# A change to a kernel

A Trainium2 kernel in raw Bass. Each change is traced through the code before it is run; then its result is given, and at the end why.

## The inputs

From the reference program:

~~~python
D_MODEL = 2048
BATCH = 1
SEQ = 256
DEPTH = 1
N_HEADS = 16
HEAD_DIM = 128
ATTN_WIDTH = N_HEADS * HEAD_DIM
MOBA_BLOCK = 256
MOBA_TOPK = 3
Q_CHUNK = 64
CONV_WIDTH = 1024
CONV_KERNEL = 31
D_FF = 5632
LN_EPS = 1e-5
DN_ALPHA = (2 * DEPTH) ** 0.25
DN_BETA = (8 * DEPTH) ** -0.25
IN_SPLITS = [ATTN_WIDTH, ATTN_WIDTH, ATTN_WIDTH, 2 * CONV_WIDTH, D_MODEL, D_MODEL]
IN_COLS = sum(IN_SPLITS)
kernel_name = "moba_conformer_gated_hybrid_deepnorm"
_drawn_inputs = setup_inputs
def setup_inputs(seed: int = 0) -> dict:
    key = jax.random.key(seed)
    ks = jax.random.split(key, 24)
    f32 = jnp.float32
    nrm = lambda k, shape, s: jax.random.normal(k, shape, f32) * s
    gain = lambda k, n: 1.0 + nrm(k, (DEPTH, n), 0.02)
    bias = lambda k, n: nrm(k, (DEPTH, n), 0.02)
    return {
        "x": jax.random.normal(ks[0], (BATCH, SEQ, D_MODEL), f32),
        "ln1_g": gain(ks[1], D_MODEL), "ln1_b": bias(ks[2], D_MODEL),
        "ffn1_wg": nrm(ks[3], (DEPTH, D_MODEL, D_FF), D_MODEL ** -0.5),
        "ffn1_wu": nrm(ks[4], (DEPTH, D_MODEL, D_FF), D_MODEL ** -0.5),
        "ffn1_wd": nrm(ks[5], (DEPTH, D_FF, D_MODEL), DN_BETA * D_FF ** -0.5),
        "w_in": nrm(ks[6], (DEPTH, D_MODEL, IN_COLS), D_MODEL ** -0.5),
        "conv_dw": nrm(ks[7], (DEPTH, CONV_KERNEL, 1, CONV_WIDTH), CONV_KERNEL ** -0.5),
        "conv_db": bias(ks[8], CONV_WIDTH),
        "conv_ln_g": gain(ks[9], CONV_WIDTH), "conv_ln_b": bias(ks[10], CONV_WIDTH),
        "w_conv_out": nrm(ks[11], (DEPTH, CONV_WIDTH, D_MODEL), DN_BETA * CONV_WIDTH ** -0.5),
        "w_attn_out": nrm(ks[12], (DEPTH, ATTN_WIDTH, D_MODEL), DN_BETA * ATTN_WIDTH ** -0.5),
        "w_out": nrm(ks[13], (DEPTH, D_MODEL, D_MODEL), DN_BETA * D_MODEL ** -0.5),
        "ln2_g": gain(ks[14], D_MODEL), "ln2_b": bias(ks[15], D_MODEL),
        "ffn2_wg": nrm(ks[16], (DEPTH, D_MODEL, D_FF), D_MODEL ** -0.5),
        "ffn2_wu": nrm(ks[17], (DEPTH, D_MODEL, D_FF), D_MODEL ** -0.5),
        "ffn2_wd": nrm(ks[18], (DEPTH, D_FF, D_MODEL), DN_BETA * D_FF ** -0.5),
        "ln3_g": gain(ks[19], D_MODEL), "ln3_b": bias(ks[20], D_MODEL),
    }
def setup_inputs(seed=0):
    import zlib
    import numpy as np
    out = dict(_drawn_inputs(seed))
    spreads = {}
    factors = {'ln1_g': 2.681,
     'ln1_b': 2.69,
     'conv_db': 8.0,
     'conv_ln_g': 160.699,
     'conv_ln_b': 168.867,
     'ln2_g': 2.757,
     'ln2_b': 2.718,
     'ln3_g': 24.644,
     'ln3_b': 24.365}
    for name, (base, spread) in spreads.items():
        noise = np.random.default_rng([zlib.crc32(name.encode()), seed]).standard_normal(out[name].shape)
        drawn = base * np.exp(spread * noise) if base else spread * noise
        out[name] = __import__('jax').numpy.asarray(drawn.astype(out[name].dtype))
    for name, factor in factors.items():
        out[name] = (out[name] * factor).astype(out[name].dtype)
    return out
~~~

## The kernel

This version passes the check below. Parts that the changes do not touch are left out, as marked.

~~~python
from contextlib import ExitStack
import numpy as np
import concourse.bass as bass
from concourse import mybir
F32 = mybir.dt.float32
F32R = mybir.dt.float32r
ACT = mybir.ActivationFunctionType
ALU = mybir.AluOpType
AX_X = mybir.AxisListType.X
P = 128
D = 2048
T = 256
TT = T // P
FF = 5632
H = 16
DH = 128
CC = 1024
TAPS = 31
PAD = TAPS - 1
EPS = 1e-5
ALPHA = 2.0 ** 0.25
SCALE = DH ** -0.5
COLS = 512
UK = 2
# ... lines 25 to 29 left out
KD = D // P
UD = KD // UK
KF = FF // P
UF = KF // UK
KC = CC // P
UC = KC // UK
NFF = FF // COLS
ND = D // COLS
BLK = COLS // P
HG = 4
NG = H // HG
# ... lines 41 to 47 left out
MIX_SLOTS = 8
# ... lines 49 to 83 left out
BLOCK_CHUNKS = tuple((Q_COL + g * COLS, K_COL + g * COLS, V_COL + g * COLS) for g in range(NG)) + (
    (GA_COL + 2 * COLS, GA_COL, GA_COL + COLS), (GA_COL + 3 * COLS, GC_COL, GC_COL + COLS))
BLOCKS = len(BLOCK_CHUNKS)
GATE_CHUNKS = (GC_COL + 2 * COLS, GC_COL + 3 * COLS)
GATES = len(GATE_CHUNKS)
LAST_COLS = (slice(0, 2 * COLS), slice(2 * COLS, 3 * COLS), slice(3 * COLS, D))
# ... lines 90 to 96 stand in the diff
    return 2 <= b < NFF
def rows_of(b):
    if b == 1:
        return {"D3": (0, 0), "D4": (0, 1)}
    if b == NFF - 1:
        return {"D1": (b - 2, 2), "D2": (b - 2, 3), "D3": (b - 1, 2), "D4": (b - 1, 3)}
    return {"D1": (b - 2, 2), "D2": (b - 2, 3), "D3": (b - 1, 0), "D4": (b - 1, 1)}
class Groups:
    def __init__(self):
        self.at, self.first, self.load_at, self.row_no, self.sum_no, self.tail = {}, {}, {}, {}, {}, []
# ... lines 107 to 109 left out
        for f in range(2):
# ... lines 111 to 119 left out
            for b in range(1, NFF):
# ... lines 121 to 123 left out
                for g, name in enumerate(groups):
# ... lines 125 to 141 left out
            for g, (j, c) in enumerate(TAIL):
# ... lines 143 to 150 left out
    def mixing(self, n, sums):
        self.begin["mix"] = (n, len(self.order))
        self.first["conv"] = n
        for c, col in enumerate(CONV_CHUNKS):
# ... lines 155 to 159 left out
        for m, name in enumerate(PAIR):
# ... lines 161 to 169 left out
        for g, (q_col, k_col, v_col) in enumerate(BLOCK_CHUNKS):
            self.number("mix", g, True)
            for m, name in enumerate(MIXING if g else FIRST_MIXING):
# ... lines 173 to 178 left out
            for name in MIXING_SUMS if g <= NG else MIXING_SUMS[:1] + MIXING_SUMS[2:]:
# ... lines 180 to 184 left out
        for c, col in enumerate(GATE_CHUNKS):
# ... lines 186 to 193 left out
    def slots(self):
        where, wait, count, seen = [], [], [], [0] * MIX_SLOTS
# ... lines 196 to 223 left out
        return where, wait, count
# ... lines 225 to 257 left out
def segments():
    attn_out = Segment(None, UD, 1, ND)
    conv_out = Segment(attn_out, ND * UC, ND, 1)
    mix_out = Segment(conv_out, UD, 1, ND)
    return attn_out, conv_out, mix_out
def build(nc, stream, groups, xT, x, ln, conv_ln, conv_w, conv_b, consts, out):
    attn_out, conv_out, mix_out = segments()
# ... lines 265 to 268 left out
    bounce = nc.dram_tensor("bounce", (TT, QD, STEP, QD, BLK, STEP), F32, kind="Internal").ap()
    k_bounce = nc.dram_tensor("k_bounce", (QD, STEP, QD, TT, BLK, STEP), F32, kind="Internal").ap()
    q_bounce = nc.dram_tensor("q_bounce", (QD, STEP, QD, TT, BLK, STEP), F32, kind="Internal").ap()
    kept = nc.dram_tensor("kept", (P, TT, D), F32, kind="Internal").ap()
    heads_out = nc.dram_tensor("heads_out", (NG, P, HG, T), F32, kind="Internal").ap()
    ctx = ExitStack()
    with ctx:
        base = -(-nc.sbuf_base // 64) * 64
        top = [base]
        def place(name, shape, dt=F32, at=None):
            size = 4 * int(np.prod(shape[1:]))
            if at is None:
                at = top[0]
                top[0] += -(-size // 32) * 32
            return nc.alloc_sbuf_tensor_at(name, shape, dt, offset=at)
# ... lines 284 to 290 left out
        res_at = top[0]
        res = place("res", [P, TT, D])
        x_at = top[0]
        top[0] = hid_end = x_at + 8 * KD * T + 8 * KF * T
        at = [x_at]
# ... lines 296 to 304 left out
        hT_hi = ffn("hT_hi", [P, 2 * BLK, T], F32R)
        hT_lo = ffn("hT_lo", [P, 2 * BLK, T], F32R)
# ... lines 307 to 312 left out
        h_sq = place("h_sq", [P, TT, QD, BLK, STEP], at=c_at)
        zeros = place("zeros", [P, COLS], F32R, at=c_at)
        assert at[0] <= hid_end
        act_at = top[0]
        act_sb = place("act_sb", [P, TT, COLS])
        h_in = place("h_in", [P, TT, QD, BLK, STEP], at=act_at)
# ... lines 319 to 328 left out
        x_stage = place("x_stage", [P, KD, T], at=h_at)
        ln_gb = {0: place("ln1_gb", [P, 2, D], at=more_at)}
        ln_gb[2] = ln_gb[0]
        oT = place("oT", [P, H, T], at=h_at)
        oT_lo = place("oT_lo", [P, H, T], F32R, at=h_at)
        oT_hi = place("oT_hi", [P, H, T], F32R, at=more_at)
        at = [c_at - 4 * GW]
# ... lines 336 to 340 left out
        ch = mix("ch", [P, KC, PAD + T])
        alibi = mix("alibi", [P, SC + H])
        cw = mix("cw", [P, KC * TAPS + KC])
        stats = mix("stats", [P, TT, ND, 6])
        assert at[0] <= hid_end
        at = [res_at]
        qT = mix("qT", [P, HG, T])
        kT = mix("kT", [P, QD, TT, BLK, STEP])
        pr_at = at[0]
# ... lines 350 to 355 stand in the diff
        k_sb = place("k_sb", [P, TT, COLS], at=pr_at)
        q_sq = place("q_sq", [P, QD, TT, BLK, STEP], at=pr_at)
        gate_q = place("gate_q", [P, TT, COLS], at=res_at + 4 * HG * T)
        s_hi_at = x_at + 4 * S1 * 2 * GK * P
        s_lo_at = raw_F_at + 4 * S1 * 2 * GK * P
# ... lines 361 to 363 left out
        cT_hi = place("cT_hi", [P, KC, T], F32R, at=x_at)
        cT_lo = place("cT_lo", [P, KC, T], F32R, at=x_at + 4 * KC * T)
# ... lines 366 to 369 left out
        def sem(name):
            return ctx.enter_context(nc.semaphore(name))
# ... lines 372 to 391 left out
        t3_first = sem("t3_first")
        t3b_ready = sem("t3b_ready")
        t3a_ready = sem("t3a_ready")
        t4a_ready = sem("t4a_ready")
        t4b_ready = sem("t4b_ready")
# ... lines 397 to 402 stand in the diff
        o_loaded = sem("o_loaded")
        seeded = sem("seeded")
        emptied = sem("emptied")
        x_hi = sem("x_hi")
        x_lo = sem("x_lo")
# ... lines 408 to 434 left out
        ch_ready = sem("ch_ready")
        conv_step = sem("conv_step")
# ... lines 437 to 459 left out
        b_convt = b_heads + NG
# ... lines 461 to 466 left out
        t_convo = t_heads + TH * NG
# ... lines 468 to 472 left out
        def wait_lo(engine, n):
            if n < PARTED:
                engine.wait_ge(part_lo, max(h for h, part in enumerate(PARTS) if part[0] == n) + 1)
# ... lines 476 to 483 left out
        def first_sums(f, b):
            return fulls(f, b) - 16 * (1 + min(b, NG) if f == "mix" else 1 + NG if f else 0)
# ... lines 486 to 523 left out
        def last_hidden(tensor, t):
            n = BLK * ((NFF - 1) % 2)
            return tensor[:, n:n + BLK, t * P:(t + 1) * P]
        def by_step(tensor, b, t):
            n = BLK * (b % 2)
            return tensor[:, n:n + BLK, t * P:(t + 1) * P].rearrange("p b (a n) -> p a b n", a=QD)
# ... lines 530 to 534 left out
        def _(sp):
            def load(seg, i, j):
                v = seg.before(i, j, RAW)
                if v is not None:
                    sp.wait_ge(lo_ready, v)
                src = stream[bass.ds(seg.unit(i, j), 1)].rearrange("a p n -> p (a n)")
                sp.dma_start(raw[:, seg.raw(j)], src).then_inc(raw_loaded[seg.raw(j)], 16)
            def loads(seg, first=0):
                with sp.Fori(first, seg.iters) as i:
# ... lines 544 to 548 left out
            def load_gb(n, dst):
                for k in range(2):
                    sp.dma_start(dst[:, k], ln[2 * n + k:2 * n + k + 1].to_broadcast([P, D])).then_inc(gb_loaded, 16)
            def load_group(k):
                if slot_wait[k] is not None:
                    wait_lo(sp, slot_wait[k])
                sp.dma_start(g_raw[slot_of[k]][:].rearrange("p k n -> p (k n)"), groups[k]).then_inc(
                    g_loaded[slot_of[k]], 16)
            def load_part(h):
                k, first, last = PARTS[h]
                sp.dma_start(g_raw[slot_of[k]][:, first:last].rearrange("p k n -> p (k n)"),
# ... lines 560 to 564 left out
            sp.dma_start(x_stage[:, 0:2], xT[:, 0:2]).then_inc(x_loaded[0], 16)
            for h in (0, 1, 2, 3):
                load_part(h)
            sp.dma_start(x_stage[:, 2:4], xT[:, 2:4]).then_inc(x_loaded[1], 16)
            load_part(4)
            load_part(5)
            sp.dma_start(x_stage[:, 4:8], xT[:, 4:8]).then_inc(x_loaded[2], 16)
            load_part(6)
            load_part(7)
            sp.dma_start(x_stage[:, 8:16], xT[:, 8:16]).then_inc(x_loaded[3], 16)
# ... lines 575 to 578 left out
            sp.dma_start(ident[:], consts[:, 0:P]).then_inc(ident_loaded, 16)
            load_ffn(0, 6, G.load_at[0, 1, "ga"])
            sp.dma_start(res[:], x).then_inc(res_loaded, 16)
            load_ffn(0, G.load_at[0, 1, "ga"], KM)
            def slot_free(last, x):
                wait_lo(sp, G.freed[max(k for k in range(last) if slot_of[k] == x)])
# ... lines 585 to 587 left out
            def load_mixing(first, last):
                for k in range(first, last):
                    if k in G.behind_ffn:
                        sp.wait_ge(g_used, NM)
                    if k in G.behind_norm:
                        sp.wait_ge(ln_ready, 8)
# ... lines 594 to 596 left out
            sp.dma_start(alibi[:], consts[:, P:P + SC + H]).then_inc(alibi_loaded, 16)
            sp.dma_start(cw[:, 0:KC * TAPS], conv_w).then_inc(cw_loaded, 16)
            sp.dma_start(cw[:, KC * TAPS:], conv_b).then_inc(cw_loaded, 16)
# ... lines 600 to 603 left out
            sp.wait_ge(o_stored, 16 * NG)
            for g in range(NG):
                sp.dma_start(oT[:, HG * g:HG * (g + 1)], heads_out[g]).then_inc(o_loaded, 16)
# ... lines 607 to 609 left out
            for j in range(attn_out.n):
                load(attn_out, 0, j)
            sp.wait_ge(g_used, N1)
            for k in range(2):
                sp.dma_start(cgb[:, k], conv_ln[k:k + 1].to_broadcast([P, CC])).then_inc(cgb_loaded, 16)
# ... lines 615 to 621 stand in the diff
            sp.dma_start(res[:, 1], kept[:, 1]).then_inc(res_loaded, 16)
            load_once(mix_out)
            for j in range(mix_out.n):
                load(mix_out, 1, j)
            sp.wait_ge(tr_full, t_ln2)
# ... lines 627 to 630 left out
            sp.wait_ge(unit_used, mix_out.unit(ND - 1, 0))
            sp.wait_ge(lo_ready, mix_out.unit(ND - 1, UD))
            for k in range(K1 + 2, K1 + 4):
                load_group(k)
            sp.wait_ge(unit_used, mix_out.unit(ND - 1, UD))
# ... lines 636 to 640 left out
            for n, (t, cols) in enumerate(pieces):
                sp.wait_ge(ln_ready, 18 + n + 1)
                sp.dma_start(out[t * P:(t + 1) * P, cols], res[:, t, cols]).then_inc(stored, 16)
            sp.wait_ge(stored, 16 * len(pieces))
        @block.scalar
        def _(act):
            def hi(seg, i, *units):
                for j in units:
                    v = seg.before(i, j, SPLIT)
                    if v is not None:
                        act.wait_ge(unit_used, v)
                    elif j % 2 == 0:
                        act.wait_ge(g_used, max(n for n in range(N1) if n % RING == seg.split(j) // 2) + 1)
                    act.wait_ge(raw_loaded[seg.raw(j)], seg.loaded(i, j))
                    act.activation(w_hi[:, seg.split(j)], raw[:, seg.raw(j)], ACT.Copy).then_inc(hi_ready, 1)
# ... lines 656 to 660 left out
            def block_hi(dst, bank, filled):
                act.wait_ge(tr_full, filled)
                act.activation(dst, tb[:, bank].rearrange("p (b n) -> p b n", b=BLK), ACT.Copy).then_inc(lhs_hi, 1)
            def after_norm(t0, b0, ahead):
# ... lines 665 to 667 left out
                def keep_raw(n):
                    t, p = NORM_ORDER[n]
                    act.wait_ge(lhs_lo, b0 + n + 1)
                    act.activation(raw_F[:, (S2, S3)[t], GK * p:GK * (p + 1)],
                                   tb[:, 2 * t + p % 2].rearrange("p (b n) -> p b n", b=BLK), ACT.Copy).then_inc(s_raw, 1)
# ... lines 673 to 689 left out
            def g_split(n, source):
                if n >= RING:
                    act.wait_ge(g_used, n - RING + 1)
                if N1 <= n < N1 + RING:
                    act.wait_ge(unit_used, max(u for u in range(mix_out.unit(ND - 1, UD)) if (u + SPLIT0) % SPLIT // 2 == n % RING) + 1)
                act.activation(g_hi[:, n % RING], source[:], ACT.Copy).then_inc(g_hi_ready, 1)
# ... lines 696 to 703 left out
            def hidden_hi(f, b):
                for t in range(TT):
                    act.wait_ge(hid_in[t], 16 * QD * (trips(f, b) + 1))
                    act.activation(by_step(hT_hi, b, t), h_in[:, t], ACT.Copy).then_inc(h_hi, 1)
            def factors_hi(f):
                for n, s_n in enumerate((S1, S3, S2, S4)):
                    act.wait_ge(s_made, 4 * factors(f) + n + 1)
                    act.activation(xF_hi[:, s_n], raw_F[:, s_n], ACT.Copy).then_inc(x_hi, 1)
# ... lines 712 to 727 left out
            def seed(f, b, name):
# ... lines 729 to 742 left out
                for t, bank in enumerate(row_banks(b, name)):
                    act.activation(bank, res[:, t, c * COLS:(c + 1) * COLS], ACT.Copy,
                                   scale=1.0 if j else ALPHA).then_inc(seeded, 1)
            def empty(f, b, name):
                j, c = rows_of(b)[name]
                act.wait_ge(g_used, G.at[f, b, name] + 1)
                for t, bank in enumerate(row_banks(b, name)):
                    act.activation(res[:, t, c * COLS:(c + 1) * COLS], bank, ACT.Copy).then_inc(emptied, 1)
            def fork(f, b, dst, src, behind):
                act.wait_ge(g_used, G.at[f, b, behind] + 1)
                act.activation(dst, src, ACT.Copy).then_inc(forked, 1)
# ... lines 754 to 828 left out
            def hidden_hi_last(f):
                for t in range(TT):
                    act.wait_ge(h_turned, TT * f + t + 1)
                    act.activation(last_hidden(hT_hi, t), last_turn(t), ACT.Copy).then_inc(h_hi, 1)
            def seed_last(f, first, last):
                for c, t in TAIL_SEEDS[first:last]:
                    act.activation(tail_bank(c, t), res[:, t, c * COLS:(c + 1) * COLS], ACT.Copy).then_inc(tail_seeded, 1)
            def tail(f):
# ... lines 837 to 857 left out
                if f == 0:
                    act.wait_ge(var_ready, 1)
                    for c in (2, 3):
                        act.activation(res[:, 0, c * COLS:(c + 1) * COLS], tail_bank(c, 0), ACT.Copy).then_inc(tail_out, 1)
# ... lines 862 to 870 left out
            def part_split(h):
                k, first, last = PARTS[h]
                act.wait_ge(part_loaded[h], 16)
                act.activation(g_hi[:, k, first:last], g_raw[slot_of[k]][:, first:last], ACT.Copy).then_inc(part_hi, 1)
            def quarter_hi(p):
                act.wait_ge(x_loaded[3], 16)
                for t in range(TT):
                    act.activation(piece(p, t)[0], x_stage[:, GK * p:GK * (p + 1), t * P:(t + 1) * P],
                                   ACT.Copy).then_inc(x_hi, 1)
            for q, blocks in enumerate((slice(0, 2), slice(2, 4), slice(4, 8))):
                act.wait_ge(x_loaded[q], 16)
                act.activation(xF_hi[:, A11:A21 + 1, blocks], x_stage[:, blocks].rearrange("p k (t n) -> p t k n", t=TT),
                               ACT.Copy).then_inc(x_hi, 1)
# ... lines 884 to 899 left out
            def conv_block(n):
                for t in range(TT):
                    act.wait_ge(tr_full, t_conv + 2 * n + t + 1)
                    act.activation(ch[:, BLK * n:BLK * (n + 1), PAD + t * P:PAD + (t + 1) * P],
                                   tb[:, t].rearrange("p (b n) -> p b n", b=BLK), ACT.Copy).then_inc(ch_ready, 1)
# ... lines 905 to 908 left out
            def keys_out(g, t):
                act.wait_ge(g_used, mix_used(g, ("P2b", "P4b")[t]))
                act.activation(k_sb[:, t], acc[:, (BY, BX)[t]], ACT.Copy if g < NG else ACT.Sigmoid).then_inc(k_out, 1)
            def queries_out(g):
# ... lines 913 to 915 left out
                for t in range(TT):
                    if g < NG:
                        act.activation(act_sb[:, t], tb[:, 2 + t], ACT.Copy).then_inc(q_out, 1)
                    else:
                        act.activation(gate_q[:, t], tb[:, 2 + t], ACT.Sigmoid).then_inc(q_out, 1)
            def queries_turned(g):
                act.wait_ge(q_loaded, 16 * QD * (g + 1))
                if g:
                    act.wait_ge(o_stored, 16 * g)
                for t in range(TT):
                    act.activation(qT[:, :, t * P:(t + 1) * P].rearrange("p b (a n) -> p a b n", a=QD), q_sq[:, :, t],
                                   ACT.Copy).then_inc(qT_ready, 1)
# ... lines 928 to 934 left out
            def weights_turned(g, pair):
                for h in (2 * pair, 2 * pair + 1):
                    act.wait_ge(tr_full, turned(g) + HG + h + 1)
                    act.activation(pT[:, h], tb[:, h % 2, 0:SC], ACT.Copy).then_inc(pT_ready, 1)
            def heads_done(g, pair):
                act.wait_ge(tr_full, turned(g) + 2 * HG + pair + 1)
                act.activation(o_sb[:, 2 * pair:2 * pair + 2], tb[:, pair].rearrange("p (h n) -> p h n", h=2),
                               ACT.Copy).then_inc(o_ready, 1)
# ... lines 943 to 973 left out
            def mixing_block(g):
                f = "mix"
                heads = 0 < g <= NG
# ... lines 977 to 1006 left out
                if g > NG:
# ... lines 1008 to 1046 left out
            def heads_hi(g):
                act.wait_ge(o_loaded, 16 * NG)
                four = slice(HG * g, HG * (g + 1))
                act.activation(oT_hi[:, four], oT[:, four], ACT.Copy).then_inc(lhs_hi, 1)
# ... lines 1051 to 1055 left out
            split_conv(6)
            factors_hi("mix")
            split_conv(7)
            conv_gate(0)
            conv_pair()
# ... lines 1061 to 1066 stand in the diff
            pair_out(sig_c[:, 0, 1], acc[:, BX], mix_used(BLOCKS - 1, "P4b"), k_out)
            split_gate(2)
            for t in range(TT):
                pair_out(sig_a[:, ND - 1, t], tb[:, 2 + t], mix_used(BLOCKS - 1, "Q4"), q_out)
            split_gate(3)
            act.wait_ge(v_out, evicted(BLOCKS - 1))
# ... lines 1073 to 1089 stand in the diff
                act.activation(ct[:, t], ct[:, t], ACT.Silu).then_inc(silu_ready, 1)
            hi(attn_out, 3, 4, 5)
            for t in range(TT):
                for half in range(2):
                    block_hi(cT_hi[:, BLK * half:BLK * (half + 1), t * P:(t + 1) * P], 2 * t + half,
                             t_convt + 2 * t + half + 1)
            hi(attn_out, 3, 6, 7)
            def merged_hi(c):
                for t in range(TT):
                    block_hi(oT_hi[:, BLK * c:BLK * (c + 1), t * P:(t + 1) * P], 2 * (c % 2) + t,
                             t_merge + 2 * c + t + 1)
            hi(conv_out, 0, *range(12))
            merged_hi(0)
            hi(conv_out, 0, 12, 13, 14, 15)
            merged_hi(1)
            hi(mix_out, 0, 0, 1, 2, 3)
            merged_hi(2)
            hi(mix_out, 0, 4, 5, 6, 7)
            merged_hi(3)
            with act.Fori(1, ND) as i:
                hi(mix_out, i, *range(UD))
# ... lines 1111 to 1118 left out
        def _(dve):
# ... lines 1120 to 1132 left out
            def block_lo(dst, hi_part, bank, done):
                dve.wait_ge(lhs_hi, done)
                dve.tensor_tensor(dst, tb[:, bank].rearrange("p (b n) -> p b n", b=BLK), f32(hi_part),
# ... lines 1136 to 1144 left out
            def loaded(k):
                dve.wait_ge(g_loaded[slot_of[k]], 16 * (slot_count[k] - sum(slot_of[h] == slot_of[k] for h in range(PARTED))))
            def add(out, a, b):
                dve.tensor_tensor(out[:], a[:], b[:], ALU.add).then_inc(t_ready, 1)
# ... lines 1149 to 1154 left out
            def gate_rows(f, b, between=None):
# ... lines 1156 to 1168 left out
                for t in range(TT):
                    dve.wait_ge(multiplied, TT * ups(f, b) + TT)
                    dve.transpose(h_sq[:, t].rearrange("p c b n -> p b c n"),
                                  act_sb[:, t].rearrange("p (b c n) -> p b c n", b=BLK, c=QD)).then_inc(squared, 1)
# ... lines 1173 to 1328 left out
            def add_rows(t, cols, seg, i, uses):
                tile_full(seg, i, 0, seg.n - 1, t)
                dve.scalar_tensor_tensor(out=res[:, t, cols], in0=res[:, t, cols], scalar=ALPHA, in1=acc[:, t],
                                         op0=ALU.mult, op1=ALU.add).then_inc(acc_out[0], 1)
# ... lines 1333 to 1335 left out
            def finish_stats(t, last, groups):
# ... lines 1337 to 1339 left out
                dve.tensor_scalar(var_eps[:, t], mv[:, t, 1:2], EPS, None, ALU.add).then_inc(var_ready, 1)
# ... lines 1341 to 1354 left out
            def scaled(t, pieces, gb, marks):
                for p, mark in zip(pieces, marks):
                    cols = slice(p * COLS, (p + 1) * COLS)
                    dve.wait_ge(ln_step, mark)
                    dve.scalar_tensor_tensor(out=res[:, t, cols], in0=act_sb[:, p % 2], scalar=rstd[:, t],
                                             in1=gb[:, 1, cols], op0=ALU.mult, op1=ALU.add).then_inc(ln_ready, 1)
# ... lines 1361 to 1420 left out
            for q, blocks in enumerate((slice(0, 2), slice(2, 4), slice(4, 8))):
# ... lines 1422 to 1488 left out
                    dve.tensor_tensor(act_sb[:, t], act_sb[:, t], acc[:, 2 + t], ALU.mult).then_inc(acc_out[1], 1)
            def tap(m):
                for n, tiles in enumerate(TAP_ROUNDS):
                    if m < TAPS * len(tiles):
# ... lines 1493 to 1500 stand in the diff
                    rows = ch[:, c, j:j + T]
                    w = cw[:, c * TAPS + j:c * TAPS + j + 1]
                    dve.wait_ge(conv_step, max(2, m + 3 - behind))
                    if j == 0:
                        ins = dve.tensor_scalar(taps_sum[k], rows, w, cw[:, KC * TAPS + c:KC * TAPS + c + 1],
                                                ALU.mult, ALU.add)
                    else:
                        ins = dve.scalar_tensor_tensor(out=rows if j == TAPS - 1 else taps_sum[k], in0=rows,
                                                       scalar=w, in1=taps_sum[k], op0=ALU.mult, op1=ALU.add)
                    ins.then_inc(conv_step, 1)
                taps_done[0] += count
            def biased_scores(g, pair):
                for h in (2 * pair, 2 * pair + 1):
                    dve.wait_ge(tr_full, turned(g) + h + 1)
                    dve.scalar_tensor_tensor(out=pr[:, h], in0=alibi[:, 0:SC],
                                             scalar=alibi[:, SC + HG * g + h:SC + HG * g + h + 1],
                                             in1=tb[:, h % 2, 0:SC], op0=ALU.mult, op1=ALU.add).then_inc(s_ready, 1)
# ... lines 1518 to 1523 left out
            def normalised(g):
# ... lines 1525 to 1527 left out
                for h in range(HG):
                    for q, cols in enumerate((slice(0, P), slice(P, SC))):
# ... lines 1530 to 1532 left out
            def values(g):
                if 0 < g <= NG:
                    dve.wait_ge(tr_full, turned(g))
                for t in range(TT):
# ... lines 1537 to 1539 left out
                    if g > NG:
                        dve.wait_ge(g_used, mix_used(g, "P7b"))
                    dve.tensor_tensor(vt[:, t] if g <= NG else sig_c[:, 1, t], acc[:, bank], act_sb[:, t],
                                      ALU.subtract).then_inc(v_out, 1)
            def square(dst, src, squared_one):
                dve.transpose(dst.rearrange("p c b n -> p b c n"),
                              src.rearrange("p (b c n) -> p b c n", b=BLK, c=QD)).then_inc(squared_one, 1)
# ... lines 1547 to 1555 left out
            def conv_pair():
# ... lines 1557 to 1561 left out
                add(qa, qa, ra)
# ... lines 1563 to 1565 left out
                add(qb, qb, rb)
# ... lines 1567 to 1569 left out
                add(qa, qa, ua)
# ... lines 1571 to 1574 left out
                add(qb, qb, ub)
# ... lines 1576 to 1591 left out
            def mixing_block(g):
# ... lines 1593 to 1595 left out
                heads = 0 < g <= NG
# ... lines 1597 to 1606 left out
                add(qa, qa, ra)
# ... lines 1608 to 1611 left out
                taps(counts[0])
                lo_group(f, g, "Q2", "Q2")
                if heads:
                    load_done(f, g, "rb")
                    split_done(f, g, "P1b")
                    add(qb, qb, rb)
                load_done(f, g, "ua")
                if not g:
                    dve.wait_ge(t_ready, G.sum_no[f, g, "T1a"])
                    add(ra, ra, ua)
                lo_group(f, g, "P5a", "qa")
                split_done(f, g, "P5a")
                add(qa, qa, ua)
                taps(counts[1])
# ... lines 1626 to 1629 left out
                add(qb, qb, ub)
# ... lines 1631 to 1638 left out
                taps(counts[2])
                lo_group(f, g, "P7a", "ra")
                lo_group(f, g, "P7b", "rb")
                taps(counts[3])
# ... lines 1643 to 1645 left out
                taps(counts[4])
                lo_group(f, g, "P4a", "qa")
                taps(counts[5])
                lo_group(f, g, "P2a", "ga")
                taps(counts[6])
                lo_group(f, g, "P2b", "gb")
                taps(counts[7])
                lo_group(f, g, "P4b", "qb")
                taps(counts[8])
                lo_group(f, g, "Q4", "Q4")
# ... lines 1656 to 1661 stand in the diff
            for m in range(4):
                factor_sum("mix", m)
            lo_conv(6)
            factor_lo("mix", 0)
            factor_lo("mix", 1)
# ... lines 1667 to 1669 left out
            conv_pair()
            dve.wait_ge(cw_loaded, 32)
            dve.wait_ge(kept_out, 16 * TT * ND)
            dve.wait_ge(alibi_loaded, 16)
            for g in range(BLOCKS):
# ... lines 1675 to 1681 stand in the diff
                    dve.wait_ge(lhs_hi, b_heads + n + 1)
                    dve.tensor_tensor(oT_lo[:, four], oT[:, four], f32(oT_hi[:, four]),
                                      ALU.subtract).then_inc(lhs_lo, 1)
            def attn_rows(i, tiles=range(TT)):
                for t in tiles:
                    tile_full(attn_out, i - 1, 0, UD - 1, t)
                    dve.tensor_tensor(sig_a[:, i - 1, t], attn_gate(i - 1)[:, t], acc[:, 2 + t],
                                      ALU.mult).then_inc(acc_out[1], 1)
            def conv_stats(t, half):
                dve.wait_ge(tr_full, t_convo + TT * half + t + 1)
# ... lines 1692 to 1711 stand in the diff
                dve.wait_ge(rstd_ready, rs[0] + 1 + t)
                marks = []
                for half in range(2):
                    cols = slice(half * COLS, (half + 1) * COLS)
                    marks.append(step(dve.scalar_tensor_tensor(
                        out=ct[:, t, cols], in0=tb[:, 2 * t + half], scalar=mv[:, t, 0:1], in1=cgb[:, 0, cols],
                        op0=ALU.subtract, op1=ALU.mult)))
                dve.wait_ge(ln_step, marks[-1])
                dve.scalar_tensor_tensor(out=ct[:, t], in0=ct[:, t], scalar=rstd[:, t], in1=cgb[:, 1],
                                         op0=ALU.mult, op1=ALU.add).then_inc(ln_ready, 1)
            finish_stats(0, conv_stats(0, 1), 2)
            lo(attn_out, 2, 7)
            finish_stats(1, conv_stats(1, 1), 2)
            conv_norm(0)
            lo(attn_out, 3, 0)
            attn_rows(3, (0,))
            lo(attn_out, 3, 1)
            conv_norm(1)
            lo(attn_out, 3, 2, 3)
# ... lines 1731 to 1733 left out
            lo(attn_out, 3, 4, 5)
            for t in range(TT):
                for half in range(2):
                    blocks, rows = slice(BLK * half, BLK * (half + 1)), slice(t * P, (t + 1) * P)
                    block_lo(cT_lo[:, blocks, rows], cT_hi[:, blocks, rows], 2 * t + half,
                              b_convt + 2 * t + half + 1)
            lo(attn_out, 3, 6, 7)
            def merge(c):
# ... lines 1742 to 1744 left out
                for t in range(TT):
                    dve.wait_ge(acc_out[0], 2 * (u0_convo + c) + t + 1)
                    dve.tensor_tensor(sig_a[:, c, t], sig_a[:, c, t], sig_c[:, c, t], ALU.add).then_inc(merged, 1)
            def merged_lo(c):
                for t in range(TT):
                    blocks, rows = slice(BLK * c, BLK * (c + 1)), slice(t * P, (t + 1) * P)
# ... lines 1751 to 1795 left out
            for n, cols in enumerate(LAST_COLS):
                dve.wait_ge(ln_step, marks[min(n, 1)])
                dve.scalar_tensor_tensor(out=res[:, 1, cols], in0=res[:, 1, cols], scalar=rstd[:, 1],
                                         in1=gb[:, 1, cols], op0=ALU.mult, op1=ALU.add).then_inc(ln_ready, 1)
        @block.gpsimd
        def _(pool):
# ... lines 1802 to 1814 left out
            def add_from_hbm(f, b, onto, name, ready):
                k = G.load_at[f, b, name]
                pool.dma_start(out=source(f, b, onto)[:].rearrange("p k n -> p (k n)"), in_=groups[k],
                               accum_op=ALU.add).then_inc(ready, 16)
            def round_trips(f):
                for b in range(NFF - 1):
# ... lines 1821 to 1825 left out
                    if is_full(b + 1):
                        k = G.load_at[f, b + 1, "rb"]
                        pool.wait_ge(g_loaded[slot_of[k]], 16 * (slot_count[k] - sum(slot_of[h] == slot_of[k] for h in range(PARTED))))
# ... lines 1829 to 1840 left out
            def store_heads(g):
                pool.wait_ge(o_ready, 2 * g + 2)
                pool.dma_start(heads_out[g], o_sb[:]).then_inc(o_stored, 16)
# ... lines 1844 to 1862 left out
            def mixing_sums(g):
# ... lines 1864 to 1879 left out
                pool.wait_ge(g_loaded[slot_of[k]], 16 * (slot_count[k] - sum(slot_of[h] == slot_of[k] for h in range(PARTED))))
# ... lines 1881 to 1902 left out
        def _(pe):
# ... lines 1904 to 2162 left out
            def turns_behind(r0, b0):
# ... lines 2164 to 2166 left out
                return after, {at: wait_lhs(b0 + n + 1) for n, at in enumerate(needed)}
# ... lines 2168 to 2171 left out
            def turn_conv(n):
                for t in range(TT):
                    pe.wait_ge(acc_out[1], 2 * n + t + 1)
                    if n == 1:
                        pe.wait_ge(ch_ready, t + 1)
                    turn_act(t, t)
            def scores(g, pair):
                if pair:
                    pe.wait_ge(s_ready, HG * g + 2)
                else:
# ... lines 2182 to 2185 left out
                    else:
                        pe.wait_ge(ch_ready, 4)
# ... lines 2188 to 2197 left out
            def outputs(g, pair):
                pe.wait_ge(pT_ready, HG * g + 3 + pair)
                pe.wait_ge(v_out, evicted(g))
                for h in (2 * pair, 2 * pair + 1):
                    o = tb[:, pair, (h % 2) * T:(h % 2 + 1) * T]
                    cols = slice(h * DH, (h + 1) * DH)
                    pe.matmul(o, vt[:, 0, cols], pT[:, h, 0:T], start=True, stop=False)
                    mm = pe.matmul(o[:, P:T], vt[:, 1, cols], pT[:, h, T:SC], start=False, stop=True)
# ... lines 2206 to 2233 left out
            def mixing_block(g):
                f = "mix"
                heads = 0 < g <= NG
# ... lines 2237 to 2287 left out
            for c in range(GATES):
                pair = gate_pair(c)
                if c < 2:
                    pe.wait_ge((v_out, k_out)[c], evicted(BLOCKS - 1))
                else:
                    pe.wait_ge(acc_out[pair], TT * gate_use(c))
# ... lines 2294 to 2300 stand in the diff
                    turn(2 * t + half, [ch[:, BLK * half + n, PAD + t * P:PAD + (t + 1) * P] for n in range(BLK)])
            def turn_conv_rows():
                for t in range(TT):
                    pe.wait_ge(silu_ready, t + 1)
                    for half in range(2):
                        turn(2 * t + half, [ct[:, t, half * COLS + n * P:half * COLS + (n + 1) * P] for n in range(BLK)])
            chunk(attn_out, 0, 0, UD, 1, oT_parts, u1_attn, ready={(0, 0): wait_lhs(b_convt)})
            chunk(attn_out, 1, 0, UD, 1, oT_parts, u1_attn + 1, after={(3, 0): lambda: turn_conv_out(0)})
            chunk(attn_out, 2, 0, UD, 1, oT_parts, u1_attn + 2, after={(3, 1): lambda: turn_conv_out(1)})
            chunk(attn_out, 3, 0, UD, 1, oT_parts, u1_attn + 3, after={(3, 0): turn_conv_rows})
            def turn_merged(c):
                for t in range(TT):
# ... lines 2313 to 2315 left out
                    turn(2 * (c % 2) + t, [sig_a[:, c, t, n * P:(n + 1) * P] for n in range(BLK)])
# ... lines 2317 to 2319 left out
            chunk(mix_out, 0, 0, UD, 0, oT_parts, u0_mix, groups=groups_of(UD)[:1], ready={(0, 0): wait_lhs(b_merge + 4)},
# ... lines 2321 to 2350 left out
def kernel(**inputs):
# ... lines 2352 to 2355 left out
    arrays = {
        "stream": mix_stream(i),
        "groups": group_stream(i),
        "xT": np.ascontiguousarray(x.T.reshape(KD, P, T).transpose(1, 0, 2)),
# ... lines 2360 to 2362 left out
        "conv_w": np.ascontiguousarray(i["conv_dw"][0, :, 0].reshape(TAPS, KC, P).transpose(2, 1, 0).reshape(P, -1)),
        "conv_b": np.ascontiguousarray(i["conv_db"][0].reshape(KC, P).T),
# ... lines 2365 to 2369 left out
    out = nc.dram_tensor("out_0", (T, D), F32, kind="ExternalOutput").ap()
    build(nc, *args, out)
    r = _run(nc, [{f"in_{n}": a for n, a in arrays.items()}], core_ids=[0])
    return r.results[0]["out_0"].reshape(1, T, D)
~~~

## The check

Each version is built for the chip and then run in the instruction-level simulator with its race detector on. The run must end, and the outputs must be finite and agree with the reference within bounds. A version can fail by a data race, a semaphore race, a deadlock, NaN or inf, wrong values, a read of memory that it has not written, or a refusal by the build. The simulator fills memory that was never written with NaN and refuses most reads of bytes that still belong to an earlier tile.

## Change 1, to the kernel above

~~~diff
--- before.py
+++ after.py
@@ -90,7 +90,10 @@
 HEADS_AT = (3, 4, 5, 6)
 HEAD_TAPS = (0, 0, 0, 0, 2, 2, 3, 3, 3, 3)
 BLOCK_TAPS = ((3, 3, 1, 1, 3, 1, 1, 1, 1, 1), *([HEAD_TAPS] * NG), (1, 1, 2, 2, 1, 2, 2, 2, 2, 2))
-TAP_ROUNDS = ((0, 1), (2, 3), (4, 5), (6, 7))
+TAP_ROUNDS = ((0, 1), (2, 3))
+SHARED = ((4, 5), (6, 7))
+OWN_TAPS = sum(TAPS * len(tiles) for tiles in TAP_ROUNDS)
+SHARED_ADDS = (TAPS - 1) * len(SHARED)
 TAIL = ((9, 0), (9, 1), (10, 0), (10, 1), (10, 2), (10, 3))
 TAIL_SEEDS = ((0, 0), (0, 1), (1, 0), (1, 1), (2, 0), (3, 0), (2, 1), (3, 1))
 def is_full(b):
@@ -350,6 +353,8 @@
         pr = mix("pr", [P, HG, SC])
         cacc = mix("cacc", [P, 2, T])
         taps_sum = [cacc[:, 0], cacc[:, 1]]
+        shared_sum = place("shared_sum", [P, 2, 2, T], at=res_at)
+        shared_product = place("shared_product", [P, 2, 2, T], at=act_at)
         assert at[0] <= x_at
         o_sb = place("o_sb", [P, HG, T], at=res_at)
         pT = place("pT", [P, HG, SC], at=pr_at)
@@ -397,6 +402,7 @@
         kept_out = sem("kept_out")
         k_out = sem("k_out")
         q_out = sem("q_out")
+        tap_products = sem("tap_products")
         v_out = sem("v_out")
         o_ready = sem("o_ready")
         o_stored = sem("o_stored")
@@ -615,7 +621,7 @@
             for j in range(attn_out.n):
                 load(attn_out, 1, j)
             loads(attn_out, 2)
-            sp.wait_ge(conv_step, 2 + KC * TAPS)
+            sp.wait_ge(conv_step, 2 + OWN_TAPS + SHARED_ADDS)
             sp.wait_ge(acc_out[1], 2 * (u1_attn + 3))
             sp.dma_start(res[:, 0], kept[:, 0]).then_inc(res_loaded, 16)
             load_once(conv_out)
@@ -1061,6 +1067,24 @@
             act.wait_ge(kept_out, 16 * TT * ND)
             for g in range(BLOCKS):
                 mixing_block(g)
+            products_done = [0]
+            def tap_rounds(rounds):
+                for r in range(products_done[0], min(products_done[0] + rounds, TAPS * len(SHARED))):
+                    j, n = r // len(SHARED), r % len(SHARED)
+                    if j == 0:
+                        act.wait_ge(o_stored, 16 * NG)
+                        act.wait_ge(ch_ready, 4)
+                    elif j > 1:
+                        act.wait_ge(conv_step, 2 + OWN_TAPS + r - 2 * len(SHARED) + 1)
+                    for k, c in enumerate(SHARED[n]):
+                        w = cw[:, c * TAPS + j:c * TAPS + j + 1]
+                        if j == 0:
+                            act.activation(shared_sum[:, n, k], ch[:, c, j:j + T], ACT.Identity, scale=w,
+                                           bias=cw[:, KC * TAPS + c:KC * TAPS + c + 1]).then_inc(tap_products, 1)
+                        else:
+                            act.activation(shared_product[:, n, k], ch[:, c, j:j + T], ACT.Copy,
+                                           scale=w).then_inc(tap_products, 1)
+                products_done[0] += rounds
             split_gate(0)
             pair_out(sig_c[:, 0, 0], acc[:, BY], mix_used(BLOCKS - 1, "P2b"), k_out)
             split_gate(1)
@@ -1073,17 +1097,25 @@
             for t in range(TT):
                 act.activation(sig_c[:, 1, t], sig_c[:, 1, t], ACT.Sigmoid)
             heads_hi(0)
+            tap_rounds(6)
             for g in range(PIECES, PIECES * GATES):
                 if g % PIECES == PIECES - 1:
                     gate_out(g // PIECES - 1)
                 split_gate(g)
+                tap_rounds(4)
                 if g in HEADS_AT:
                     heads_hi(HEADS_AT.index(g))
             hi(attn_out, 0, 0, 1, 2, 3)
             gate_out(GATES - 1)
-            hi(attn_out, 0, 4, 5, 6, 7)
-            hi(attn_out, 1, *range(UD))
-            hi(attn_out, 2, *range(UD))
+            for j in range(4, UD):
+                tap_rounds(2)
+                hi(attn_out, 0, j)
+            for j in range(UD):
+                tap_rounds(2)
+                hi(attn_out, 1, j)
+            for j in range(UD):
+                tap_rounds(2)
+                hi(attn_out, 2, j)
             hi(attn_out, 3, 0, 1, 2, 3)
             for t in range(TT):
                 act.wait_ge(ln_ready, 8 + t + 1)
@@ -1493,8 +1525,20 @@
                         j, k = m // len(tiles), m % len(tiles)
                         return j, k, tiles[k], len(tiles if j or not n else TAP_ROUNDS[n - 1])
                     m -= TAPS * len(tiles)
+            def shared_taps(rounds):
+                for r in range(shared_done[0], min(shared_done[0] + rounds, TAPS * len(SHARED))):
+                    j, n = r // len(SHARED), r % len(SHARED)
+                    if j == 0:
+                        continue
+                    add_no = r - len(SHARED)
+                    c = SHARED[n][0]
+                    dve.wait_ge(tap_products, 2 * (r + 1))
+                    dve.wait_ge(conv_step, 2 + OWN_TAPS + max(0, add_no - 1))
+                    dve.tensor_tensor(ch[:, c:c + 2, PAD:PAD + T] if j == TAPS - 1 else shared_sum[:, n], shared_sum[:, n],
+                                      shared_product[:, n], ALU.add).then_inc(conv_step, 1)
+                shared_done[0] += rounds
             def taps(count):
-                for m in range(taps_done[0], min(taps_done[0] + count, KC * TAPS)):
+                for m in range(taps_done[0], min(taps_done[0] + count, OWN_TAPS)):
                     j, k, c, behind = tap(m)
                     if j == 0 and k == 0:
                         dve.wait_ge(ch_ready, 2 if c == 0 else 4)
@@ -1656,6 +1700,7 @@
                 values(g)
                 taps(counts[9])
             taps_done = [0]
+            shared_done = [0]
             dve.wait_ge(g_lo_ready, lo_count(G.freed[max(k for k in range(G.begin["gates"][1]) if slot_of[k] == 5)]))
             dve.memset(ch[:, :, 0:PAD], 0.0).then_inc(conv_step, 2)
             lo_conv(5)
@@ -1675,7 +1720,8 @@
                 mixing_block(g)
             for g in range(PIECES * GATES):
                 lo_gate(g)
-                taps(10 if g - 1 in HEADS_AT else 12)
+                taps(4)
+                shared_taps(2 if g - 1 in HEADS_AT else 3)
                 if g - 1 in HEADS_AT:
                     n = HEADS_AT.index(g - 1)
                     four = slice(HG * n, HG * (n + 1))
@@ -1692,20 +1738,20 @@
                 return dve.bn_stats(stats[:, t, half], tb[:, 2 * t + half])
             for j in range(UD):
                 lo(attn_out, 0, j)
-                taps(4)
+                shared_taps(2)
             for j in range(UD):
                 lo(attn_out, 1, j)
                 if j in (1, 3):
                     attn_rows(1, (j // 2,))
-                taps(3)
+                shared_taps(2)
             for t in range(TT):
                 step(conv_stats(t, 0))
             for j in range(4):
                 lo(attn_out, 2, j)
-                taps(3)
+                shared_taps(2)
             attn_rows(2)
             lo(attn_out, 2, 4)
-            taps(KC * TAPS - taps_done[0])
+            shared_taps(TAPS * len(SHARED) - shared_done[0])
             lo(attn_out, 2, 5, 6)
             dve.wait_ge(cgb_loaded, 32)
             def conv_norm(t):
@@ -2294,7 +2340,7 @@
                 for p in range(PIECES):
                     plain_piece(G.first["gates"] + PIECES * c + p, (acc[:, 2 * pair], acc[:, 2 * pair + 1]), p)
             def turn_conv_out(half):
-                pe.wait_ge(conv_step, TAPS * (next(r for r in TAP_ROUNDS if BLK * half + BLK - 1 in r)[-1] + 1) + 2)
+                pe.wait_ge(conv_step, 2 + OWN_TAPS + half * SHARED_ADDS)
                 pe.wait_ge(q_out, 2 * BLOCKS)
                 pe.wait_ge(o_ready, 2 * NG)
                 for t in range(TT):
~~~

### Trace

1. The hunks, in order.
 - Constants: `TAP_ROUNDS` keeps tiles 0-3. `SHARED` holds (4,5),(6,7). `OWN_TAPS` = 31*4 = 124 and `SHARED_ADDS` = 30*2 = 60.
 - Placement: `shared_sum` at `res_at`, `shared_product` at `act_at`, each [128,2,2,256] F32, 4096 bytes per partition.
 - A new semaphore `tap_products`.
 - SP waits for `conv_step` of 2+124+60 = 186 before it reloads `res[:, 0]`.
 - ACT: `tap_rounds` makes products; `tap_rounds(6)` follows `heads_hi(0)`, then 4 per gate piece, then 2 per unit of `attn_out` 0 to 2.
 - DVE: `shared_taps` adds them; `taps` is capped at `OWN_TAPS`; `shared_done` starts at 0.
 - DVE gates: `taps(4)` then `shared_taps(2 or 3)`; later calls become `shared_taps(2)` and a final catch-up.
 - PE: `turn_conv_out(half)` waits for 126 or 186.

2. Totals of `conv_step`. The memset gives 2, each own tap 1, each shared add 1. Rounds r run 0..61 and r = 0, 1 are skipped, so 60 adds: 2+124+60 = 186, which matches SP and PE `half=1`. PE `half=0` needs tiles 0-3, at 126. Old totals were 2+248 = 250 for all tiles and 31*4+2 = 126 for half 0, so the passing code's exact counts leave no room for another incrementer of this semaphore. The targets agree with each other.

3. New buffers. Does `shared_sum` overwrite live bytes? `o_sb` and `qT` start at `res_at`, each 4*256*4 = 4096 bytes, and `gate_q` starts at `res_at + 4096`. At j = 0 ACT waits for `o_stored` of 16*NG = 64, so all four stores of `o_sb` are complete. The stored outputs descend from the scores that read `qT`. That overlap closes. `shared_product` covers `act_sb` exactly (2*512*4 = 4096 bytes). The last printed mixing reader of `act_sb` is `values(g)` on DVE, which increments `v_out`, and ACT has passed `act.wait_ge(v_out, evicted(BLOCKS - 1))`. `gate_out`'s body is left out, so nothing is claimed about it.

4. Inputs of the products. ACT reads `ch[:, c, j:j+T]`, pad columns included, and `cw`. The pad comes from the DVE memset and `cw` from two DMAs that DVE awaits with `dve.wait_ge(cw_loaded, 32)`. Both precede the `v_out` increments that ACT awaits, and the Trainium skill's TensorE page says VectorE's queue is strict FIFO. The data columns are ACT's own writes, waited by `ch_ready` of 4. Scale and bias are [P,1] F32 operands, which the skill's ScalarE page allows.

5. Reuse of the product slot. r writes slot n = r%2. For j > 1 ACT waits for `2 + OWN_TAPS + r - 4 + 1`; at r = 4 that is 127, the count after add_no 0, which is r = 2, the previous reader of slot 0. At r = 5 it is 128. The last, r = 61, waits for 184, after add_no 57 = r 59. Exact on the assumption that all 124 own taps precede every shared add.

6. Is that assumption met on DVE? Own taps issued by the mixing blocks: block 0 has 3+3+1+1+3+1+1+1+1+1 = 16. `HEAD_TAPS` is 0+0+0+0+2+2+3+3+3+3 = 16, four times, 64. The last block has 1+1+2+2+1+2+2+2+2+2 = 17. All ten calls `taps(counts[0])` to `taps(counts[9])` are printed. The sum is 97, leaving 27 of 124 for the gates.

7. First gate trip, g = 0. `lo_gate(0)` is followed by `taps(4)`: m = 97..100. `taps_done` is 101 and `conv_step` can reach at most 2+101 = 103. Then g-1 = -1 is not in `HEADS_AT` (3,4,5,6), so `shared_taps(3)` takes r = 0, 1, 2. r = 0 and 1 have j = 0 and `continue`. r = 2 gives j = 1, n = 0, add_no = 0, and emits `dve.wait_ge(tap_products, 6)` and `dve.wait_ge(conv_step, 2 + OWN_TAPS + max(0, -1))`, a wait for 126.

8. Can anything lift `conv_step` from 103 to 126? The printed increments are the memset, `taps` and `shared_taps`, all on DVE. The remaining 23 taps stand behind this wait in DVE's own stream: with four pieces per gate, the calls at g = 1..6 would issue 4+4+4+4+4+3. An in-order stream does not pass its own wait. SP, ACT and PE only wait on this semaphore. So DVE waits for increments that it would issue itself.

9. Could hidden lines have issued 23 more taps before g = 0? The `taps` calls need `cw_loaded`, whose wait stands directly before the blocks loop. The loop's body shows the ten indexed calls at its own level. The old tail also balances without extras: 97 + 4*12 + 4*10 = 185, +32 = 217, +24 = 241, +12 reaches the cap of 248. Nothing printed supports a larger start.

10. The other engines. ACT's `tap_rounds(6)` reaches r = 4 and waits for 127, also unreachable from 103, so its later gate splits stop too. PE's `turn_conv_out(0)` needs 126 and SP's reload 186. The kernel cannot drain. The first two products per slot pair, r = 0..3, need no shared add, so `tap_products` can reach 8 and satisfies the 6; the blocked condition is `conv_step` alone.

11. Weighing. The counts for slot reuse and the final totals are consistent, and no printed access overlaps live data before the stall. The interleaving of `shared_taps` into the gate loop before own taps finish is fatal on every schedule: DVE holds at 103 of 126. The forecast is a hang in the first gate trip.

Verdict before the run: it deadlocks (chance of passing: 3 in 100).

### Result

The version deadlocked.

~~~text
DeadlockException: Deadlock detected!
simulate(): machine quiescent with 54 timeline(s) still parked — deadlock:
  core 0 I-13672: parked on SemWait { wait: SyncWait { sync_type: semaphore, id: 139, ant_name: Some("g_lo_ready"), wait_mode: sem_ge_imm, wait_value: Some(317), wait_reg: None }, receive_overhead_ns: 29 }
  core 0 I-1
~~~

## Trying a fix

Steps 7 and 8 found this: at `g = 0`, `shared_taps(3)` waits for `conv_step` 126 while 103 is reachable. The message, cut after its first timeline, shows a wait for `g_lo_ready` 317, likely the stopped DVE's downstream. All own taps must precede the first shared add.

~~~diff
--- before.py
+++ after.py
@@ -1721,5 +1721,5 @@
             for g in range(PIECES * GATES):
                 lo_gate(g)
-                taps(4)
+                taps(OWN_TAPS - taps_done[0])
                 shared_taps(2 if g - 1 in HEADS_AT else 3)
                 if g - 1 in HEADS_AT:
~~~

The first gate trip now issues the remaining 27 own taps, so `conv_step` reaches 126 before the first shared add; later trips issue none. Every threshold keeps its meaning, and rounds 4 and 5 on ACT need only adds from trips 0 and 1. DVE later needs ACT about two units ahead, which ring depths left out could refuse. Another user of `act_sb` in left-out lines is the other risk. Passing is likelier than not. Chance of passing: 76 in 100.

The patched version passed the check.

The run confirms the patch in the simulator; it was not run on a chip. It cures the fault and keeps the shared sums, but gives up interleaving the last 23 own taps with gate trips 1 to 6. In the cause, "must precede the first shared add" holds only while both are counted on `conv_step` with these thresholds; counting the adds apart would be another mend. The DVE reading of the message rests on left-out lines.

## Why change 1 failed

DVE takes its instructions in order, so a wait must be met by increments issued before it or on another engine. Before the change one chain of taps carried `conv_step`, and on it each tap waited only for the memset and earlier taps. The same waits would hang a chip: the Trainium skill's page on debugging hangs names an unsatisfiable set of semaphore waits as a cause of hangs.

The trace in hindsight. The forecast before the first run was right, and steps 6 to 8 decided it. Step 1 is false in "2 per unit of `attn_out` 0 to 2": for `attn_out` 0 the loop is `range(4, UD)`, so its units 0 to 3 get none. Its "4 per gate piece" likewise covers only `range(PIECES, PIECES * GATES)`. With four pieces and `UD` = 8 the rounds are 6 + 16 + 8 + 16 + 16 = 62, exactly `TAPS * len(SHARED)`. Steps 8 and 9 use four pieces per gate, though the value of `PIECES` is left out; the deadlock does not need it. Step 9 is wrong in "directly before": DVE's waits for `kept_out` and `alibi_loaded` stand between the wait for `cw_loaded` and the loop, which changes no count. Step 3 left `gate_out` open; the patched version keeps the same buffers and passed, which settles that doubt for the simulator only.

To carry over. When a new chain of instructions is interleaved with an old one on the same engine and shares its semaphore, sum, at each new wait, the increments that the engine has already issued and those that can still come from elsewhere without passing that wait, and compare the sum with the waited value; a correct final total does not show that the wait can be met there.
